# A change to a kernel

A Trainium2 kernel in raw Bass. Each change is traced through the code before it is run; then its result is given, and at the end why.

## The reference

~~~python
import jax, jax.numpy as jnp
from jax import lax
import numpy as np
D_MODEL = 1024
BATCH = 1
SEQ = 256
DEPTH = 2
N_MEM = 256
BRANCH_WIDTH = 512
N_BRANCH = 3
MLA_HEADS = 8
MLA_NOPE = 64
MLA_ROPE = 32
MLA_QK = MLA_NOPE + MLA_ROPE
MLA_V = BRANCH_WIDTH // MLA_HEADS
Q_RANK = 384
KV_RANK = 256
ROPE_THETA = 10000.0
Q_BLOCK = 128
SG_CHUNK = 128
SG_GROUPS = 4
SG_WIDTH = BRANCH_WIDTH
X_HEADS = 4
X_HEAD_DIM = BRANCH_WIDTH // X_HEADS
D_FF = 2688
N_EXPERTS = 8
TOP_K = 2
D_FF_EXPERT = 3584
N_DENSE = (DEPTH + 1) // 2
N_MOE = DEPTH // 2
EPS = 1e-6
P_DQ = Q_RANK
P_DKV = KV_RANK
P_KR = MLA_ROPE
P_SG = 2 * SG_WIDTH
P_XQ = X_HEADS * X_HEAD_DIM
P_GATE = N_BRANCH * D_MODEL
P_TOTAL = P_DQ + P_DKV + P_KR + P_SG + P_XQ + P_GATE
SPLITS = [P_DQ, P_DQ + P_DKV, P_DQ + P_DKV + P_KR, P_DQ + P_DKV + P_KR + P_SG,
          P_DQ + P_DKV + P_KR + P_SG + P_XQ]
kernel_name = 'hybrid_mla_sgmlp_mem_moe_encoder'
def rmsnorm(x, g):
    xf = x.astype(jnp.float32)
    y = xf * lax.rsqrt(jnp.mean(xf * xf, axis=-1, keepdims=True) + EPS)
    return (y * g.astype(jnp.float32)).astype(x.dtype)
def rope(t, positions):
    r = t.shape[-1]
    inv_freq = 1.0 / (ROPE_THETA ** (jnp.arange(0, r, 2, dtype=jnp.float32) / r))
    ang = positions.astype(jnp.float32)[..., None] * inv_freq
    cos = jnp.cos(ang)[:, :, None, :]
    sin = jnp.sin(ang)[:, :, None, :]
    tf = t.astype(jnp.float32)
    t1, t2 = tf[..., : r // 2], tf[..., r // 2:]
    out = jnp.concatenate([t1 * cos - t2 * sin, t1 * sin + t2 * cos], axis=-1)
    return out.astype(t.dtype)
def mla_branch(c_q_raw, c_kv_raw, k_r_raw, positions, g_q, g_kv, w_uq, w_uk, w_uv):
    b, s, _ = c_q_raw.shape
    c_q = rmsnorm(c_q_raw, g_q)
    q = (c_q @ w_uq).reshape(b, s, MLA_HEADS, MLA_QK)
    q = jnp.concatenate([q[..., :MLA_NOPE], rope(q[..., MLA_NOPE:], positions)], axis=-1)
    q = q * (MLA_QK ** -0.5)
    c_kv = rmsnorm(c_kv_raw, g_kv)
    k_nope = (c_kv @ w_uk).reshape(b, s, MLA_HEADS, MLA_NOPE)
    v = (c_kv @ w_uv).reshape(b, s, MLA_HEADS, MLA_V)
    k_rope = rope(k_r_raw[:, :, None, :], positions)
    k = jnp.concatenate([k_nope, jnp.broadcast_to(k_rope, (b, s, MLA_HEADS, MLA_ROPE))], axis=-1)
    qb = q.reshape(b, s // Q_BLOCK, Q_BLOCK, MLA_HEADS, MLA_QK).transpose(1, 0, 2, 3, 4)
    def attend(q_blk):
        sc = jnp.einsum('bqhd,bkhd->bhqk', q_blk, k).astype(jnp.float32)
        pr = jax.nn.softmax(sc, axis=-1).astype(v.dtype)
        return jnp.einsum('bhqk,bkhd->bqhd', pr, v)
    o = lax.map(attend, qb)
    return o.transpose(1, 0, 2, 3, 4).reshape(b, s, MLA_HEADS * MLA_V)
def spatial_gating_branch(z, g_v, w_s, b_s):
    b, s, _ = z.shape
    z = jax.nn.gelu(z)
    u, v = z[..., :SG_WIDTH], z[..., SG_WIDTH:]
    v = rmsnorm(v, g_v)
    vc = v.reshape(b, s // SG_CHUNK, SG_CHUNK, SG_GROUPS, SG_WIDTH // SG_GROUPS)
    sg = jnp.einsum('gij,bnjgc->bnigc', w_s, vc) + b_s.T[None, None, :, :, None]
    return u * sg.reshape(b, s, SG_WIDTH)
def memory_branch(q_raw, mem_n, w_mkv):
    b, s, _ = q_raw.shape
    q = q_raw.reshape(b, s, X_HEADS, X_HEAD_DIM) * (X_HEAD_DIM ** -0.5)
    kv = mem_n @ w_mkv
    m = kv.shape[1]
    k = kv[..., :BRANCH_WIDTH].reshape(b, m, X_HEADS, X_HEAD_DIM)
    v = kv[..., BRANCH_WIDTH:].reshape(b, m, X_HEADS, X_HEAD_DIM)
    sc = jnp.einsum('bshd,bmhd->bhsm', q, k).astype(jnp.float32)
    pr = jax.nn.softmax(sc, axis=-1).astype(v.dtype)
    return jnp.einsum('bhsm,bmhd->bshd', pr, v).reshape(b, s, BRANCH_WIDTH)
def swiglu(h, w1, w3, w2):
    return (jax.nn.silu(h @ w1) * (h @ w3)) @ w2
def moe_swiglu(h, w_router, w1, w3, w2):
    logits = (h @ w_router).astype(jnp.float32)
    top_v, top_i = lax.top_k(logits, TOP_K)
    wts = jax.nn.softmax(top_v, axis=-1)
    combine = jnp.sum(jax.nn.one_hot(top_i, N_EXPERTS, dtype=jnp.float32) * wts[..., None], axis=-2)
    combine = combine.astype(h.dtype)
    out = jnp.zeros_like(h)
    for e in range(N_EXPERTS):
        out = out + combine[..., e:e + 1] * swiglu(h, w1[e], w3[e], w2[e])
    return out
def setup_inputs(seed: int = 0) -> dict:
    key = jax.random.key(seed)
    ks = iter(jax.random.split(key, 40))
    f32 = jnp.float32
    def nrm(shape, fan_in):
        return jax.random.normal(next(ks), shape, f32) * (fan_in ** -0.5)
    def gain(shape):
        return 1.0 + 0.02 * jax.random.normal(next(ks), shape, f32)
    x = jax.random.normal(next(ks), (BATCH, SEQ, D_MODEL), f32)
    mem = jax.random.normal(next(ks), (BATCH, N_MEM, D_MODEL), f32)
    positions = jnp.broadcast_to(jnp.arange(SEQ, dtype=jnp.int32), (BATCH, SEQ))
    return {
        'x': x,
        'mem': mem,
        'positions': positions,
        'g_mix': gain((DEPTH, D_MODEL)),
        'w_in': nrm((DEPTH, D_MODEL, P_TOTAL), D_MODEL),
        'g_q': gain((DEPTH, Q_RANK)),
        'g_kv': gain((DEPTH, KV_RANK)),
        'w_uq': nrm((DEPTH, Q_RANK, MLA_HEADS * MLA_QK), Q_RANK),
        'w_uk': nrm((DEPTH, KV_RANK, MLA_HEADS * MLA_NOPE), KV_RANK),
        'w_uv': nrm((DEPTH, KV_RANK, MLA_HEADS * MLA_V), KV_RANK),
        'g_sg': gain((DEPTH, SG_WIDTH)),
        'w_s': nrm((DEPTH, SG_GROUPS, SG_CHUNK, SG_CHUNK), SG_CHUNK),
        'b_s': gain((DEPTH, SG_GROUPS, SG_CHUNK)),
        'g_mem': gain((D_MODEL,)),
        'w_mkv': nrm((DEPTH, D_MODEL, 2 * BRANCH_WIDTH), D_MODEL),
        'w_br': nrm((DEPTH, N_BRANCH, BRANCH_WIDTH, D_MODEL), BRANCH_WIDTH),
        'b_gate': 0.02 * jax.random.normal(next(ks), (DEPTH, N_BRANCH, D_MODEL), f32),
        'w_out': nrm((DEPTH, D_MODEL, D_MODEL), D_MODEL),
        'g_ffn': gain((DEPTH, D_MODEL)),
        'dense_w1': nrm((N_DENSE, D_MODEL, D_FF), D_MODEL),
        'dense_w3': nrm((N_DENSE, D_MODEL, D_FF), D_MODEL),
        'dense_w2': nrm((N_DENSE, D_FF, D_MODEL), D_FF),
        'w_router': nrm((N_MOE, D_MODEL, N_EXPERTS), D_MODEL),
        'moe_w1': nrm((N_MOE, N_EXPERTS, D_MODEL, D_FF_EXPERT), D_MODEL),
        'moe_w3': nrm((N_MOE, N_EXPERTS, D_MODEL, D_FF_EXPERT), D_MODEL),
        'moe_w2': nrm((N_MOE, N_EXPERTS, D_FF_EXPERT, D_MODEL), D_FF_EXPERT),
        'g_final': gain((D_MODEL,)),
    }
def reference(x, mem, positions, g_mix, w_in, g_q, g_kv, w_uq, w_uk, w_uv, g_sg, w_s, b_s,
              g_mem, w_mkv, w_br, b_gate, w_out, g_ffn, dense_w1, dense_w3, dense_w2,
              w_router, moe_w1, moe_w3, moe_w2, g_final):
    b, s, d = x.shape
    mem_n = rmsnorm(mem, g_mem)
    for l in range(DEPTH):
        h = rmsnorm(x, g_mix[l])
        p = h @ w_in[l]
        c_q, c_kv, k_r, z_sg, q_x, gate_logits = jnp.split(p, SPLITS, axis=-1)
        y_a = mla_branch(c_q, c_kv, k_r, positions, g_q[l], g_kv[l], w_uq[l], w_uk[l], w_uv[l])
        y_b = spatial_gating_branch(z_sg, g_sg[l], w_s[l], b_s[l])
        y_c = memory_branch(q_x, mem_n, w_mkv[l])
        ys = jnp.stack([y_a, y_b, y_c], axis=2)
        yd = jnp.einsum('bsnw,nwd->bsnd', ys, w_br[l])
        gates = jax.nn.sigmoid(gate_logits.reshape(b, s, N_BRANCH, d) + b_gate[l])
        x = x + jnp.sum(gates * yd, axis=2) @ w_out[l]
        h = rmsnorm(x, g_ffn[l])
        if l % 2 == 0:
            j = l // 2
            x = x + swiglu(h, dense_w1[j], dense_w3[j], dense_w2[j])
        else:
            j = l // 2
            x = x + moe_swiglu(h, w_router[j], moe_w1[j], moe_w3[j], moe_w2[j])
    return rmsnorm(x, g_final)
_drawn_inputs = setup_inputs
def setup_inputs(seed=0):
    import zlib
    import numpy as np
    out = dict(_drawn_inputs(seed))
    spreads = {}
    factors = {'g_q': 6.596,
     'g_kv': 5.954,
     'g_sg': 9.946,
     'g_mem': 8.0,
     'b_gate': 4.501,
     'g_final': 7.881,
     'b_s': 7.286,
     'g_ffn': 3.768}
    for name, (base, spread) in spreads.items():
        noise = np.random.default_rng([zlib.crc32(name.encode()), seed]).standard_normal(out[name].shape)
        drawn = base * np.exp(spread * noise) if base else spread * noise
        out[name] = __import__('jax').numpy.asarray(drawn.astype(out[name].dtype))
    for name, factor in factors.items():
        out[name] = (out[name] * factor).astype(out[name].dtype)
    return out
~~~

## The kernel

This version passes the check below. Parts that the changes do not touch are left out, as marked.

~~~python
from contextlib import ExitStack
import numpy as np
import concourse.bass as bass
from concourse import mybir
F32 = mybir.dt.float32
F32R = mybir.dt.float32r
I32 = mybir.dt.int32
U32 = mybir.dt.uint32
ALU = mybir.AluOpType
ACT = mybir.ActivationFunctionType
AX_X = mybir.AxisListType.X
P = 128
CAP = 128
# ... lines 14 to 19 left out
HALF = 512
# ... lines 21 to 23 left out
    def __init__(self, bank, use, per=0):
        self.bank, self.use, self.per = bank, use, per
def plan_psum(depth, heads, x_heads, fcd, nblk):
    groups, used, turn = {}, [0] * 8, [0]
    def take(name, bank=None, among=(0, 1, 2, 3, 6, 7)):
        if bank is None:
            bank = among[turn[0] % len(among)]
            turn[0] += 1
        used[bank] += 1
        groups[name] = Group(bank, used[bank])
# ... lines 34 to 36 left out
    for l in range(depth):
# ... lines 38 to 71 left out
        if l % 2 == 0:
# ... lines 73 to 76 left out
            for n in range(4):
                take(("y", l, n), bank=4 + n)
            turn[0] = 0
        else:
# ... lines 81 to 88 stand in the diff
                inside.append(("e1", b, 2 * (b % 2)))
# ... lines 90 to 99 stand in the diff
            for name, n, bank in inside:
                groups[name, n].per = used[bank] - start[bank]
# ... lines 102 to 115 left out
    for kind in ("qT", "kT"):
# ... lines 117 to 127 left out
def build(nc, x, mem, positions, g_mix, w_in, g_q, g_kv, w_uq, w_uk, w_uv, g_sg, w_s, b_s, g_mem,
          w_mkv, w_br, b_gate, w_out, g_ffn, dense_w1, dense_w3, dense_w2, w_router, moe_w1, moe_w3,
          moe_w2, g_final, out):
    DEPTH, D, PT = w_in.shape
    SEQ = x.shape[1]
    QR, KVR = g_q.shape[1], g_kv.shape[1]
    SG = g_sg.shape[1]
    G = w_s.shape[1]
    NBR, BW = w_br.shape[1], w_br.shape[2]
    NOPE, ROPE, H, XH = 64, 32, 8, 4
    QK = NOPE + ROPE
    FD, FE, NE = dense_w1.shape[2], moe_w1.shape[3], moe_w1.shape[1]
    T, KD = SEQ // P, D // P
    KB = BW // P
    FCD, FCM = FD // P, FE // P
    BD, BM = 2, 4
    ND, NM = -(-FCD // BD), FCM // BM
# ... lines 145 to 149 left out
    JOBS = NE * (-(-SEQ // CAP))
# ... lines 151 to 153 left out
    with ExitStack() as ctx:
        def sb(name, shape, dt=F32):
            return ctx.enter_context(nc.sbuf_tensor(name, shape, dt))
        def sem(name):
            return ctx.enter_context(nc.semaphore(name))
# ... lines 159 to 164 left out
        x_sb = sb("x_sb", [P, T, D])
        hn = sb("hn", [P, T, D])
        hT = [sb(f"hT_{i}", [P, KD, SEQ], F32R) for i in ("hi", "lo")]
        mT = [sb(f"mT_{i}", [P, KD, SEQ], F32R) for i in ("hi", "lo")]
        yT = [sb(f"yT_{i}", [P, 2, KB, SEQ], F32R) for i in ("hi", "lo")]
        cqkv = sb("cqkv", [P, T, QR + KVR + ROPE])
        cT = sb("cT", [P, 5, SEQ])
        sgv = sb("sgv", [P, T * SG])
        qxT = sb("qxT", [P, XH, SEQ])
        mkT = sb("mkT", [P, XH, SEQ])
        mv = sb("mv", [P, T, BW])
        pbuf = sb("pbuf", [P, T * D])
# ... lines 177 to 183 stand in the diff
        half_gate = sb("half_gate", [P, DEPTH * NBR * KD])
        inv_freq = sb("inv_freq", [P, ROPE // 2])
        pos_i = sb("pos_i", [P, T], I32)
# ... lines 187 to 199 left out
        logits = sb("logits", [P, T, NE])
        top_v = sb("top_v", [P, T, 8])
        top_i = sb("top_i", [P, T, 8], U32)
        top_f = sb("top_f", [P, T, 8])
# ... lines 204 to 212 stand in the diff
        q_sb = scratch[:, 0:T * H * QK].rearrange("p (t h d) -> p t h d", t=T, h=H)
        k_sb = scratch[:, 1536:1536 + T * H * QK].rearrange("p (t h d) -> p t h d", t=T, h=H)
        v_sb = scratch[:, 3072:3072 + T * BW].rearrange("p (t c) -> p t c", t=T)
        qT = scratch[:, 4096:4096 + H * SEQ].rearrange("p (h s) -> p h s", h=H)
# ... lines 217 to 219 left out
        junk, pT_flat = pbuf[:, 0:2 * HALF], pbuf[:, 2 * HALF:]
# ... lines 221 to 236 left out
        g32_d = pT_flat[:, 0:2 * SEQ].rearrange("p (n s) -> p n s", n=2)
        gated_d = [v[:, :, 0:BD, :] for v in yT]
        silu_m = junk.rearrange("p (n s) -> p n s", n=2)
# ... lines 240 to 253 stand in the diff
                        ("kv", DEPTH * 2), ("sg", DEPTH * G), ("gate", DEPTH * NBR * KD)):
            c_of[name] = at
# ... lines 256 to 271 left out
        consts = sem("consts")
# ... lines 273 to 276 left out
        hn_ready = sem("hn_ready")
# ... lines 278 to 289 left out
        silu_ready = sem("silu_ready")
        gap_ready = sem("gap_ready")
# ... lines 292 to 305 stand in the diff
            return w[r0:r1, c0:c1].rearrange("(k p) c -> p k c", p=P)
        pieces, nth_piece = [], {}
# ... lines 308 to 356 left out
        def e_source(kind, b, half, e, shift=0):
            if kind == "w2":
                r0 = (b * BM + half * BM // 2) * P
                src = moe_w2[0, shift:, :, :][e, r0:r0 + BM // 2 * P, :]
            else:
                w = moe_w1 if kind == "w1" else moe_w3
                src = w[0, shift:, :, :][e, half * D // 2:(half + 1) * D // 2, b * BM * P:(b + 1) * BM * P]
# ... lines 364 to 370 left out
        PER_E = len(e_pieces)
# ... lines 372 to 385 left out
        def full(eng, name, j=0):
            reached(eng, name, j)
            return banks[groups[name].bank]
        def read(eng, name, j=0):
            g = groups[name]
            eng.wait_ge(bank_free[g.bank], g.use + g.per * j)
        def free(ins, name):
            ins.then_inc(bank_free[groups[name].bank], 1)
# ... lines 394 to 401 left out
        def room(name, after=0):
            limit = marks[name][0] + after
            for m, n in enumerate(split_order):
                key, slot = pieces[n][:2]
# ... lines 406 to 416 left out
        def job_room(name, after=0):
            limit = marks[name][0] + after
            return sum(1 for i in range(PER_E + EARLY)
                       if i < SPLIT or marks[("e_piece",) + e_pieces[i - SPLIT]][0] < limit)
        block = ctx.enter_context(nc.Block())
        @block.gpsimd
        def _(pool):
            nc.gpsimd.memset(ident[:, :], 0.0).then_inc(pool_step, 1)
            pool.wait_ge(pool_step, 1)
            nc.gpsimd.affine_select(out=ident[:, :], in_=ident[:, :], compare_op=ALU.not_equal, fill=1.0,
                                    base=0, pattern=[[-1, P]], channel_multiplier=1).then_inc(consts, 1)
# ... lines 428 to 433 left out
            pool.dma_start(pos_i[:, :], positions[0].rearrange("(t p) -> p t", p=P),
                           allow_slow_non_contiguous=True).then_inc(pos_in, 16)
            pool.dma_start(wrt[:, :, :], w_router[0].rearrange("(k p) e -> p k e", p=P)).then_inc(router_in, 16)
            for tile in (lower, ones):
                nc.gpsimd.memset(tile[:, :], 1.0).then_inc(pool_step, 1)
            for i in range(ROPE // 2):
                f = np.float32(1.0) / np.power(np.float32(10000.0), np.float32(2 * i) / np.float32(ROPE))
                nc.gpsimd.memset(inv_freq[:, i:i + 1], float(f)).then_inc(pool_step, 1)
# ... lines 442 to 454 stand in the diff
            def mark(ins, *names):
                nonlocal count
                count += 1
                ins.then_inc(products, 1)
                if recording:
                    for name in names:
                        marks[name] = [count, 0]
            def claim(name, j=0):
                g = groups[name]
                if g.use > 1:
                    pe.wait_ge(bank_free[g.bank], g.use - 1 + g.per * j)
                return banks[g.bank]
# ... lines 467 to 488 left out
            def tok(t):
                return slice(t * P, (t + 1) * P)
            pe.wait_ge(consts, 1)
# ... lines 492 to 512 left out
            for l in range(DEPTH):
                def token_major(name, src, norm=None):
                    bs = None
                    for k in range(2):
                        w = weight((name, l, k), KD // 2)
                        width = w[0].shape[2]
# ... lines 519 to 703 left out
                if l % 2 == 0:
                    def up(b_):
                        w1 = weight(("w1", l, b_), KD)
                        last = min(BD, FCD - b_ * BD) - 1
                        for cc in range(last + 1):
# ... lines 709 to 714 left out
                            w3 = weight(("w3", l, b_), KD)
# ... lines 716 to 751 left out
            pe.wait_ge(consts, N_CONST)
            pe.wait_ge(mask_ready, 1)
            b = claim(("rank", l))
            nc.tensor.matmul(b[:, 0:NE], lower[:, :], mask[:, 0, :], start=True, stop=True)
            nc.tensor.matmul(b[:, NE:2 * NE], ones[:, :], mask[:, 0, :], start=True, stop=False)
            nc.tensor.matmul(b[:, NE:2 * NE], lower[:, :], mask[:, 1, :], start=False, stop=True)
# ... lines 758 to 775 stand in the diff
                    pe.wait_ge(lo_ready, E0 + i + 1 + PER_E * j)
                    return [w[:, (E0 + i) % SPLIT, :].rearrange("p (k c) -> p k c", k=2 if kind == "w2" else 4)
                            for w in (whi, wlo)]
                def up(kind, name, b_):
                    b = claim((name, b_), j)
# ... lines 781 to 787 stand in the diff
                def hidden_T(b_):
                    read(pe, ("e3", b_), j)
                    b = claim(("eT", b_), j)
# ... lines 791 to 793 left out
                def down(b_):
                    read(pe, ("eT", b_), j)
                    for half in range(2):
# ... lines 797 to 806 left out
                        mark(ins, ("e_piece", "w2", b_, half), *([("ey", 1)] if last else []))
                for b_ in range(NM):
                    up("w1", "e1", b_)
# ... lines 810 to 836 stand in the diff
            recording = False
# ... lines 838 to 840 left out
            overflow = pe.value_load(more[0:1, 0:1], min_val=0, max_val=1)
            with pe.If(overflow > 0):
                with pe.Fori(NE, JOBS) as j:
                    job(j)
        @block.sync
        def _(sp):
            last_in = {}
            def wait_slot(slot, scratch):
                if slot in last_in:
                    old = pieces[last_in[slot]]
                    if old[3] is None:
                        reached(sp, old[0])
                    else:
                        sp.wait_ge(lo_ready, old[3] + 1)
                if scratch is not None:
                    read(sp, ("o", scratch, T - 1))
            for t in range(T):
                sp.dma_start(hn[:, t, :], mem[0, t * P:(t + 1) * P, :]).then_inc(mem_in[t], 16)
            for n, (key, slot, parts, n_split) in enumerate(pieces):
                if n == MIX_RAW:
                    sp.dma_start(x_sb[:, :, :], x[0].rearrange("(t p) c -> p t c", p=P)).then_inc(x_in, 16)
                wait_slot(slot, key[1] if slot >= MIX_RAW and n_split is not None else None)
                offset = 0
                for src in parts:
                    chunks, width = src.shape[1], src.shape[2]
                    dst = raw[:, slot, offset:offset + chunks * width].rearrange("p (k c) -> p k c", k=chunks)
                    sp.dma_start(dst, src).then_inc(raw_in[slot], 16)
                    offset += chunks * width
                last_in[slot] = n
            def job_loads(j, e, last):
                for i in range(EARLY, PER_E + EARLY):
                    slot = i % RAW
                    sp.wait_ge(lo_ready, E0 + i - RAW + 1 + PER_E * j)
                    if i < PER_E:
                        src = e_source(*e_pieces[i], e)
                    else:
                        src = e_source(*e_pieces[i - PER_E], 0 if last else e, 0 if last else 1)
                    dst = raw[:, slot, :].rearrange("p (k c) -> p k c", k=src.shape[1])
                    sp.dma_start(dst, src).then_inc(raw_in[slot], 16)
# ... lines 880 to 883 left out
            sp.dma_start(gf_row, g_final.partition_broadcast(P)).then_inc(gf_in, 16)
            sp.wait_ge(flag_ready, 1)
            overflow = sp.value_load(more[0:1, 0:1], min_val=0, max_val=1)
# ... lines 887 to 890 left out
            for t in range(T):
                sp.wait_ge(y_final, t + 1)
                sp.dma_start(out[0, t * P:(t + 1) * P, :], hn[:, t, :]).then_inc(stored, 16)
            sp.wait_ge(stored, 16 * T)
        @block.scalar
        def _(act):
# ... lines 897 to 899 left out
            def hi_parts(m_end):
                nonlocal n_hi
                for m in range(n_hi, m_end):
                    n = split_order[m]
                    raw_wait(act, n)
                    if m >= SPLIT:
                        reached(act, ("piece",) + pieces[split_order[m - SPLIT]][0])
                    nc.scalar.activation(whi[:, m % SPLIT, 0:floats(n)], raw[:, pieces[n][1], 0:floats(n)],
                                         ACT.Copy).then_inc(hi_ready, 1)
                n_hi = max(n_hi, m_end)
            def own_squares():
                if n_sq:
                    act.wait_ge(squares, n_sq)
            def square(src, width, col):
                nonlocal n_sq
                own_squares()
                nc.scalar.activation(junk[:, 0:width], src, ACT.Square,
                                     accum_out=sumsq[:, col:col + 1]).then_inc(squares, 1)
                n_sq += 1
            def half_square(t, n):
                square(x_sb[:, t, n * HALF:(n + 1) * HALF], HALF, 6 + 2 * t + n)
# ... lines 921 to 929 left out
            for l in range(DEPTH):
# ... lines 931 to 1006 left out
                for step in steps:
# ... lines 1008 to 1033 left out
                    elif kind == "mo":
                        b = full(act, name)
                        nc.scalar.activation(yT[0][:, 1, step[1], :], b[:, 0:SEQ], ACT.Copy).then_inc(y_hi, 1)
# ... lines 1037 to 1043 left out
                for n in range(2):
                    b = full(act, ("oT", l, n))
                    nc.scalar.activation(yT[0][:, 0, 2 * n:2 * n + 2, :].rearrange("p h s -> p (h s)"), b[:, :],
                                         ACT.Copy).then_inc(y_hi, 1)
# ... lines 1048 to 1059 left out
                if l == DEPTH - 1:
                    act.wait_ge(router_in, 16)
                    nc.scalar.activation(router[0][:, :, 0:NE], wrt[:, :, :], ACT.Copy).then_inc(router_hi, 1)
# ... lines 1063 to 1065 left out
                if l % 2 == 0:
                    for t in range(T):
                        act.dma_start(hn[:, t, :], mem[0, t * P:(t + 1) * P, :]).then_inc(mem_in[t], 16)
                    for c in range(FCD):
                        if c == MEM_AT:
                            hi_parts(room(("up", l, c - 1), 1))
                            norm_hi(3 * l + 3, mT, c_of["mem"])
                        hi_parts(room(("up", l, c)))
# ... lines 1074 to 1081 stand in the diff
            def rows_T(name, n, j):
                b = full(act, name, j)
                for c in range(4):
# ... lines 1085 to 1092 stand in the diff
                    nonlocal n_hi
                    for i in range(n_hi, i_end):
                        act.wait_ge(raw_in[i % RAW], 16 * (PER_E // RAW) * j + (e_base[i % RAW] + 16 * (i // RAW + 1)))
                        reached(act, ("e_piece",) + e_pieces[i - SPLIT], j if i >= SPLIT else j - 1)
                        nc.scalar.activation(whi[:, (E0 + i) % SPLIT, :], raw[:, i % RAW, :],
                                             ACT.Copy).then_inc(hi_ready, 1)
                    n_hi = max(n_hi, i_end)
                def hidden_hi(b_):
                    hi_parts(job_room(("eT", b_)))
                    b = full(act, ("eT", b_), j)
                    nc.scalar.activation(gated_m[0][:, b_ % 2, :], b[:, :], ACT.Copy).then_inc(g_hi, 1)
                for b_ in range(NM):
# ... lines 1105 to 1108 left out
                    else:
                        read(act, ("e3", NM - 1 - b_), j - 1)
# ... lines 1111 to 1128 stand in the diff
            act.wait_ge(flag_ready, 1)
            overflow = act.value_load(more[0:1, 0:1], min_val=0, max_val=1)
# ... lines 1131 to 1139 stand in the diff
            def link(ins):
                nonlocal n_step
                n_step += 1
                ins.then_inc(dve_step, 1)
                dve.wait_ge(dve_step, n_step)
# ... lines 1145 to 1161 left out
            def lo_parts(m_end):
                nonlocal n_lo
                for m in range(n_lo, m_end):
                    n = split_order[m]
                    size = floats(n)
                    dve.wait_ge(hi_ready, m + 1)
                    V.tensor_tensor(wlo[:, m % SPLIT, 0:size], raw[:, pieces[n][1], 0:size],
                                    whi[:, m % SPLIT, 0:size].bitcast(F32), ALU.subtract).then_inc(lo_ready, 1)
                n_lo = max(n_lo, m_end)
            def normalise(i):
                row_scales(i)
                for t in range(T):
                    V.tensor_scalar(hn[:, t, :], x_sb[:, t, :], rin[:, 6 + t:7 + t], None,
                                    ALU.mult).then_inc(hn_ready, 1)
            def normalise_memory(loads):
                for t in range(T):
                    dve.wait_ge(mem_in[t], 16 * loads)
                    V.tensor_scalar(hn[:, t, :], hn[:, t, :], rin[:, 8 + t:9 + t], None, ALU.mult).then_inc(hn_ready, 1)
# ... lines 1180 to 1223 left out
            for l in range(DEPTH):
# ... lines 1225 to 1386 left out
                for n in range(2):
                    b = full(dve, ("oT", l, n))
                    dve.wait_ge(y_hi, l * (XH + 2) + XH + n + 1)
                    part = [v[:, 0, 2 * n:2 * n + 2, :].rearrange("p h s -> p (h s)") for v in yT]
# ... lines 1391 to 1394 left out
                for n in range(2):
                    for t in range(T):
# ... lines 1397 to 1399 left out
                        xs = x_sb[:, t, n * HALF:(n + 1) * HALF]
# ... lines 1401 to 1405 left out
                if l == DEPTH - 1:
                    dve.wait_ge(router_hi, 1)
                    V.tensor_tensor(router[1][:, :, 0:NE], wrt[:, :, :], router[0][:, :, 0:NE].bitcast(F32),
                                    ALU.subtract).then_inc(router_lo, 1)
# ... lines 1410 to 1412 left out
                if l % 2 == 0:
                    for c in range(FCD):
# ... lines 1415 to 1421 left out
                        b = banks[groups["up", l, c].bank]
                        g = g32_d[:, c % 2, :]
                        part = [v[:, c // BD % 2, c % BD, :] for v in gated_d]
# ... lines 1425 to 1434 stand in the diff
            b = full(dve, ("logits", l))
            free(V.tensor_copy(logits[:, :, :].rearrange("p t e -> p (t e)"), b[:, 0:T * NE]), ("logits", l))
# ... lines 1437 to 1441 left out
            V.tensor_tensor(gap[:, 0, :], top_v[:, :, 1], top_v[:, :, 0], ALU.subtract).then_inc(gap_ready, 1)
            dve.wait_ge(consts, N_CONST)
# ... lines 1444 to 1447 left out
            V.tensor_tensor(mask[:, :, :], hot[:, 0, :, :], hot[:, 1, :, :], ALU.add).then_inc(mask_ready, 1)
            dve.wait_ge(mask_ready, 1)
            dve.wait_ge(gap_exp, 1)
# ... lines 1451 to 1477 stand in the diff
                dve.wait_ge(rows_hi, nth)
                for c in range(4):
                    part = [v[:, n, c * CAP:(c + 1) * CAP] for v in hselT]
                    ins = V.scalar_tensor_tensor(out=part[1], in0=b[:, c * CAP:(c + 1) * CAP],
# ... lines 1482 to 1492 stand in the diff
                    nonlocal n_lo
                    for i in range(n_lo, i_end):
                        s = (E0 + i) % SPLIT
                        dve.wait_ge(hi_ready, PER_E * j + (E0 + i + 1))
                        V.tensor_tensor(wlo[:, s, :], raw[:, i % RAW, :], whi[:, s, :].bitcast(F32),
                                        ALU.subtract).then_inc(lo_ready, 1)
                    n_lo = max(n_lo, i_end)
# ... lines 1500 to 1505 left out
                for b_ in range(NM):
# ... lines 1507 to 1509 left out
                    lo_parts(job_room(("e3", b_)))
# ... lines 1511 to 1541 stand in the diff
            dve.wait_ge(flag_ready, 1)
            overflow = dve.value_load(more[0:1, 0:1], min_val=0, max_val=1)
# ... lines 1544 to 1549 stand in the diff
                V.scalar_tensor_tensor(out=hn[:, t, :], in0=x_sb[:, t, :], scalar=rin[:, 6 + t:7 + t], in1=gf_row,
                                       op0=ALU.mult, op1=ALU.mult).then_inc(y_final, 1)
# ... lines 1552 to 1554 left out
def kernel(**inputs):
# ... lines 1556 to 1559 left out
    for name in _INS:
        a = np.ascontiguousarray(inputs[name])
        arrays[f"in_{name}"] = a
        args.append(nc.dram_tensor(f"in_{name}", a.shape, mybir.dt.from_np(a.dtype), kind="ExternalInput").ap())
    args.append(nc.dram_tensor("out", inputs["x"].shape, F32, kind="ExternalOutput").ap())
    build(nc, *args)
    return run_bass_kernel_spmd(nc, [arrays], core_ids=[0]).results[0]["out"]
~~~

## The check

Each version is built for the chip and then run in the instruction-level simulator with its race detector on. The run must end, and the outputs must be finite and agree with the reference within bounds. A version can fail by a data race, a semaphore race, a deadlock, NaN or inf, wrong values, a read of memory that it has not written, or a refusal by the build. The simulator fills memory that was never written with NaN and refuses most reads of bytes that still belong to an earlier tile.

## Change 1, to the kernel above

~~~diff
--- before.py
+++ after.py
@@ -81,8 +81,8 @@
             take(("logT", l), bank=6)
             take(("logits", l), bank=7)
             take(("rank", l), bank=6)
-            take(("gather0", l, 0), bank=7)
-            take(("gather0", l, 1), bank=6)
+            take(("rows0", l, 0), bank=7)
+            take(("rows0", l, 1), bank=6)
             start = list(used)
             inside = []
             for b in range(nblk):
@@ -90,10 +90,7 @@
                 if b:
                     inside.append(("eT", b - 1, 2 * ((b - 1) % 2)))
                 inside.append(("e3", b, 2 * (b % 2) + 1))
-                if b == 0:
-                    inside.append(("selT", 0, 3))
-            inside += [("gather", 0, 7), ("eT", nblk - 1, 0), ("gather", 1, 6), ("ey", 0, 4), ("ey", 1, 5)]
-            inside += [("scatter", n, n) for n in range(4)]
+            inside += [("rows", 0, 7), ("eT", nblk - 1, 0), ("rows", 1, 6), ("ey", 0, 4), ("ey", 1, 5)]
             for name, n, bank in inside:
                 used[bank] += 1
                 groups[name, n] = Group(bank, used[bank])
@@ -177,7 +174,6 @@
         ident = sb("ident", [P, P])
         lower = sb("lower", [P, P])
         ones = sb("ones", [P, P])
-        iota_cap = sb("iota_cap", [P, CAP])
         iota_e = sb("iota_e", [P, NE])
         n_vec = 2 * DEPTH * KD + DEPTH * (3 + 2 + G) + DEPTH * NBR * KD
         cols = sb("cols", [P, n_vec + KD])
@@ -204,9 +200,9 @@
         gap = sb("gap", [P, 4, T])
         hot = sb("hot", [P, 2, T, NE])
         mask = sb("mask", [P, T, NE])
-        comb = sb("comb", [P, T, JOBS + 8])
-        rank = sb("rank", [P, T, JOBS + 8])
-        cur = sb("cur", [P, 2, T])
+        place = sb("place", [P, T, NE])
+        slot_f = sb("slot_f", [P, 2, T])
+        slot_i = sb("slot_i", [P, 2, T], I32)
         most = sb("most", [P, 2])
         more = sb("more", [P, 1], I32)
         scratch = raw[:, MIX_RAW:, :].rearrange("p n c -> p (n c)")
@@ -240,14 +236,14 @@
         g32_m = pT_flat.rearrange("p (n s) -> p n s", n=2)
         gated_m = [v[:, :, 0:2, :].rearrange("p n a s -> p n (a s)") for v in yT]
         hselT = [v[:, :, 2:4, :].rearrange("p n a s -> p n (a s)") for v in yT]
-        hT_flat = [v[:, :, :].rearrange("p k s -> p (k s)") for v in hT]
-        y_part = [v[:, 0:D] for v in hT_flat]
-        sel = hT_flat[0][:, D:D + T * CAP].rearrange("p (t s) -> p t s", t=T)
-        selT = hT_flat[0][:, D + T * CAP:D + 2 * T * CAP].rearrange("p (t s) -> p t s", t=T)
+        row_in_slot = cqkv[:, :, :].rearrange("p t c -> p (t c)")[:, 0:D]
+        y_slot = sgv[:, :]
+        picked = [hn, pbuf[:, :].rearrange("p (t c) -> p t c", t=T)]
+        rows_by_slot = nc.dram_tensor("rows_by_slot", [JOBS + 1, CAP, D], F32, kind="Internal").ap()
+        y_by_slot = nc.dram_tensor("y_by_slot", [JOBS, CAP, D], F32, kind="Internal").ap()
         router = [v[:, :, :, :].rearrange("p n k s -> p (n k s)")[:, 0:KD * P].rearrange("p (k e) -> p k e", k=KD)
                   for v in yT]
         logT = qxT[0:NE, 0, :]
-        hn_part = [v[:, :, :].rearrange("p k s -> p (k s)").rearrange("p (t c) -> p t c", t=T) for v in mT]
         gf_row = mkT[:, :, :].rearrange("p k s -> p (k s)")
         at, c_of = 0, {}
         for name, n in (("mix", DEPTH * KD), ("ffn", DEPTH * KD), ("q", DEPTH * 3),
@@ -292,14 +288,15 @@
         gap_exp = sem("gap_exp")
         mask_ready = sem("mask_ready")
         flag_ready = sem("flag_ready")
-        ey_hi = sem("ey_hi")
+        slots_known = sem("slots_known")
+        dispatched = sem("dispatched")
+        slots_moved = sem("slots_moved")
+        all_stored = sem("all_stored")
+        picked_in = [sem(f"picked_in{t}") for t in range(T)]
+        x_final = sem("x_final")
         router_hi = sem("router_hi")
         router_lo = sem("router_lo")
-        hn_hi = sem("hn_hi")
-        hn_lo = sem("hn_lo")
         y_hi = sem("y_hi")
-        cur_ready = sem("cur_ready")
-        sel_ready = sem("sel_ready")
         y_final = sem("y_final")
         def rows(w, c0, c1, r0=0, r1=None):
             r1 = w.shape[0] if r1 is None else r1
@@ -442,13 +439,23 @@
             pool.wait_ge(pool_step, 3)
             nc.gpsimd.affine_select(out=lower[:, :], in_=lower[:, :], compare_op=ALU.is_gt, fill=0.0,
                                     base=0, pattern=[[1, P]], channel_multiplier=-1).then_inc(consts, 1)
-            nc.gpsimd.iota(iota_cap[:, :], pattern=[[1, CAP]], base=0, channel_multiplier=0,
-                           allow_small_or_imprecise_dtypes=True).then_inc(consts, 1)
             nc.gpsimd.iota(iota_e[:, :], pattern=[[1, NE]], base=0, channel_multiplier=0,
                            allow_small_or_imprecise_dtypes=True).then_inc(consts, 1)
-            nc.gpsimd.memset(rank[:, :, :], -1.0).then_inc(consts, 1)
-            nc.gpsimd.memset(comb[:, :, :], 0.0).then_inc(consts, 1)
-        N_CONST = 6
+            pool.wait_ge(slots_known, 1)
+            for t in range(T):
+                pool.wait_ge(hn_ready, T * (3 * DEPTH - 1) + t + 1)
+                for n in range(2):
+                    nc.gpsimd.indirect_dma_start(
+                        out=rows_by_slot.rearrange("j s d -> (j s) d"),
+                        out_offset=bass.IndirectOffsetOnAxis(ap=slot_i[:, n, t:t + 1], axis=0),
+                        in_=hn[:, t, :], in_offset=None).then_inc(dispatched, 16)
+            pool.wait_ge(all_stored, 1)
+            for t in range(T):
+                for n in range(2):
+                    nc.gpsimd.indirect_dma_start(
+                        out=picked[t][:, n, :], out_offset=None, in_=y_by_slot.rearrange("j s d -> (j s) d"),
+                        in_offset=bass.IndirectOffsetOnAxis(ap=slot_i[:, n, t:t + 1], axis=0)).then_inc(picked_in[t], 16)
+        N_CONST = 3
         @block.tensor
         def _(pe):
             count, recording = 0, True
@@ -758,18 +765,14 @@
             nc.tensor.matmul(b[:, 2 * NE:3 * NE], ones[:, :], mask[:, 0, :], start=True, stop=False)
             ins = nc.tensor.matmul(b[:, 2 * NE:3 * NE], ones[:, :], mask[:, 1, :], start=False, stop=True)
             mark(ins, ("rank", l))
-            def gather(name, n, j):
+            def slot_rows_T(name, n, j):
                 b = claim(name, j)
                 for c in range(4):
-                    for t in range(T):
-                        for a in range(2):
-                            ins = nc.tensor.matmul(b[:, c * CAP:(c + 1) * CAP], hn_part[a][:, t, tok(4 * n + c)],
-                                                   sel[:, t, :], start=(t + a == 0), stop=(t + a == T))
+                    ins = nc.tensor.transpose(b[:, c * CAP:(c + 1) * CAP], row_in_slot[:, tok(4 * n + c)], ident[:, :])
                 mark(ins, name)
-            pe.wait_ge(hn_lo, T)
-            pe.wait_ge(sel_ready, 1)
+            pe.wait_ge(slots_moved, 16)
             for n in range(2):
-                gather(("gather0", l, n), n, 0)
+                slot_rows_T(("rows0", l, n), n, 0)
             def job(j):
                 def e_weight(kind, b_, half):
                     i = e_at[kind, b_, half]
@@ -781,7 +784,7 @@
                     for half in range(2):
                         w = e_weight(kind, b_, half)
                         if name == "e1" and b_ == 0:
-                            read(pe, ("gather", half), j - 1)
+                            read(pe, ("rows", half), j - 1)
                         ins = acc3(b[:, :], lambda a, k: hselT[a][:, half, tok(k)], lambda a, k: w[a][:, k, :],
                                    range(4), half == 0, half == 1)
                         mark(ins, ("e_piece", kind, b_, half), *([(name, b_)] if half else []))
@@ -810,27 +813,13 @@
                     if b_:
                         hidden_T(b_ - 1)
                     up("w3", "e3", b_)
-                    if b_ == 0:
-                        b = claim(("selT", 0), j)
-                        for t in range(T):
-                            ins = nc.tensor.transpose(b[:, tok(t)], sel[:, t, :].bitcast(F32), ident[:, :])
-                        mark(ins, ("selT", 0))
                     if b_:
                         down(b_ - 1)
-                pe.wait_ge(sel_ready, j + 2)
-                gather(("gather", 0), 0, j)
+                pe.wait_ge(slots_moved, 32 * j + 32)
+                slot_rows_T(("rows", 0), 0, j)
                 hidden_T(NM - 1)
-                gather(("gather", 1), 1, j)
+                slot_rows_T(("rows", 1), 1, j)
                 down(NM - 1)
-                read(pe, ("selT", 0), j)
-                for n in range(2):
-                    read(pe, ("ey", n), j)
-                    for t in range(T):
-                        b = claim(("scatter", 2 * n + t), j)
-                        for a in range(2):
-                            ins = nc.tensor.matmul(b[:, :], selT[:, t, :], y_part[a][:, n * HALF:(n + 1) * HALF],
-                                                   start=(a == 0), stop=(a == 1))
-                        mark(ins, ("scatter", 2 * n + t))
             before, names = count, set(marks)
             with pe.Fori(0, NE) as j:
                 job(j)
@@ -1074,8 +1063,6 @@
                         b = full(act, ("up", l, c))
                         nc.scalar.activation(silu_d[:, c % 4, :], b[:, 0:SEQ], ACT.Silu).then_inc(silu_ready, 1)
                     hi_parts(room(("y", l, 0)))
-            for t in range(T):
-                nc.scalar.activation(hn_part[0][:, t, :], hn[:, t, :], ACT.Copy).then_inc(hn_hi, 1)
             act.wait_ge(gap_ready, 1)
             nc.scalar.activation(gap[:, 1, :], gap[:, 0, :], ACT.Exp).then_inc(gap_exp, 1)
             gain = c_of["ffn"] + (DEPTH - 1) * KD
@@ -1085,8 +1072,10 @@
                     ins = nc.scalar.activation(hselT[0][:, n, c * CAP:(c + 1) * CAP], b[:, c * CAP:(c + 1) * CAP],
                                                ACT.Copy, scale=cols[:, gain + 4 * n + c:gain + 4 * n + c + 1])
                 ins.then_inc(rows_hi, 1)
+            act.wait_ge(dispatched, 16 * 2 * T)
+            act.dma_start(row_in_slot, rows_by_slot[0]).then_inc(slots_moved, 16)
             for n in range(2):
-                rows_T(("gather0", DEPTH - 1, n), n, 0)
+                rows_T(("rows0", DEPTH - 1, n), n, 0)
             def expert(j):
                 n_hi = EARLY
                 def hi_parts(i_end):
@@ -1111,18 +1100,19 @@
                     free(nc.scalar.activation(silu_m[:, b_ % 2, :], b[:, :], ACT.Silu), ("e1", b_))
                     if b_:
                         hidden_hi(b_ - 1)
-                    else:
-                        hi_parts(job_room(("selT", 0)))
-                        b = full(act, ("selT", 0), j)
-                        free(nc.scalar.activation(selT.rearrange("p t s -> p (t s)"), b[:, 0:T * P],
-                                                  ACT.Copy), ("selT", 0))
+                    if b_ == 1:
+                        act.dma_start(row_in_slot, rows_by_slot[1:][j]).then_inc(slots_moved, 16)
                 hidden_hi(NM - 1)
                 for n in range(2):
-                    rows_T(("gather", n), n, j)
+                    rows_T(("rows", n), n, j)
                 hi_parts(job_room(("ey", 0)))
-                for n in range(2):
-                    b = full(act, ("ey", n), j)
-                    nc.scalar.activation(y_part[0][:, n * HALF:(n + 1) * HALF], b[:, :], ACT.Copy).then_inc(ey_hi, 1)
+                act.wait_ge(slots_moved, 32 * j + 32)
+                b = full(act, ("ey", 0), j)
+                ins = nc.scalar.activation(y_slot[:, 0:HALF], b[:, :], ACT.Copy)
+                free(ins, ("ey", 0))
+                for n in range(2):
+                    read(act, ("ey", n), j)
+                act.dma_start(y_by_slot[j], y_slot).then_inc(slots_moved, 16)
                 hi_parts(PER_E + EARLY)
             with act.Fori(0, NE) as j:
                 expert(j)
@@ -1131,9 +1121,13 @@
             with act.If(overflow > 0):
                 with act.Fori(NE, JOBS) as j:
                     expert(j)
-            for n in range(4):
-                read(act, ("scatter", n), overflow * (JOBS - NE) + (NE - 1))
-                half_square(n % 2, n // 2)
+                act.wait_ge(slots_moved, 16 * (2 * JOBS + 1))
+            act.wait_ge(slots_moved, 16 * (2 * NE + 1))
+            act.sem_inc(all_stored, 1)
+            for t in range(T):
+                act.wait_ge(x_final, t + 1)
+                for n in range(2):
+                    half_square(t, n)
         @block.vector
         def _(dve):
             n_step = 0
@@ -1425,10 +1419,6 @@
                         link(V.tensor_tensor(g, silu_d[:, c % 4, :], b[:, SEQ:2 * SEQ], ALU.mult))
                         link(V.tensor_copy(part[0], g))
                         free(V.tensor_tensor(part[1], g, part[0].bitcast(F32), ALU.subtract), ("up", l, c))
-            for t in range(T):
-                dve.wait_ge(hn_hi, t + 1)
-                V.tensor_tensor(hn_part[1][:, t, :], hn[:, t, :], hn_part[0][:, t, :].bitcast(F32),
-                                ALU.subtract).then_inc(hn_lo, 1)
             l = DEPTH - 1
             b = full(dve, ("logT", l))
             free(V.tensor_copy(logT, b[0:NE, 0:SEQ]), ("logT", l))
@@ -1451,27 +1441,22 @@
             link(V.tensor_scalar(gap[:, 2, :], gap[:, 1, :], 1.0, None, ALU.add))
             link(V.reciprocal(gap[:, 3, :], gap[:, 2, :]))
             link(V.tensor_tensor(gap[:, 2, :], gap[:, 1, :], gap[:, 3, :], ALU.mult))
-            for t in range(T):
-                link(V.tensor_scalar(comb[:, t, 0:NE], hot[:, 0, t, :], gap[:, 3, t:t + 1], None, ALU.mult))
-                link(V.scalar_tensor_tensor(out=comb[:, t, 0:NE], in0=hot[:, 1, t, :], scalar=gap[:, 2, t:t + 1],
-                                            in1=comb[:, t, 0:NE], op0=ALU.mult, op1=ALU.add))
-            for p in range(1, JOBS // NE):
-                ins = V.tensor_copy(comb[:, :, p * NE:(p + 1) * NE], comb[:, :, 0:NE])
-            link(ins)
             b = full(dve, ("rank", l))
             rk = logits[:, :, :]
             link(V.scalar_tensor_tensor(out=rk, in0=b[:, 0:T * NE].rearrange("p (t e) -> p t e", t=T), scalar=1.0,
                                         in1=mask[:, :, :], op0=ALU.add, op1=ALU.mult))
             free(V.tensor_reduce(most[:, 0:1], b[:, 2 * NE:3 * NE], AX_X, ALU.max), ("rank", l))
-            for p in range(JOBS // NE):
-                ins = V.tensor_scalar(rank[:, :, p * NE:(p + 1) * NE], rk, -1.0 - p * CAP, None, ALU.add)
-            link(ins)
+            over = place[:, :, :]
+            link(V.tensor_scalar(over, rk, float(CAP), float((NE - 1) * CAP), ALU.is_gt, ALU.mult))
+            link(V.scalar_tensor_tensor(out=over, in0=rk, scalar=-1.0, in1=over, op0=ALU.add, op1=ALU.add))
+            link(V.scalar_tensor_tensor(out=over, in0=iota_e[:, :].unsqueeze(1).broadcast_to([P, T, NE]),
+                                        scalar=float(CAP), in1=over, op0=ALU.mult, op1=ALU.add))
+            for n in range(2):
+                link(V.tensor_tensor(hot[:, n, :, :], hot[:, n, :, :], over, ALU.mult))
+            link(V.tensor_reduce(slot_f[:, :, :], hot[:, :, :, :], AX_X, ALU.add))
+            V.tensor_copy(slot_i[:, :, :], slot_f[:, :, :]).then_inc(slots_known, 1)
             read(dve, ("rank", l))
             V.tensor_scalar(more[:, :], most[:, 0:1], float(CAP), None, ALU.is_gt).then_inc(flag_ready, 1)
-            def select(j):
-                for t in range(T):
-                    ins = V.tensor_scalar(sel[:, t, :], iota_cap[:, :], cur[:, 0, t:t + 1], None, ALU.is_equal)
-                ins.then_inc(sel_ready, 1)
             gain = c_of["ffn"] + (DEPTH - 1) * KD
             def rows_T(name, n, j, nth):
                 b = full(dve, name, j)
@@ -1482,11 +1467,8 @@
                                                  scalar=cols[:, gain + 4 * n + c:gain + 4 * n + c + 1],
                                                  in1=part[0].bitcast(F32), op0=ALU.mult, op1=ALU.subtract)
                 free(ins, name)
-            V.tensor_copy(cur[:, 0, :], rank[:, :, 0]).then_inc(cur_ready, 1)
-            dve.wait_ge(cur_ready, 1)
-            select(0)
             for n in range(2):
-                rows_T(("gather0", l, n), n, 0, n + 1)
+                rows_T(("rows0", l, n), n, 0, n + 1)
             def expert(j):
                 n_lo = EARLY
                 def lo_parts(i_end):
@@ -1511,31 +1493,13 @@
                     b = full(dve, ("e3", b_), j)
                     read(dve, ("e1", b_), j)
                     free(V.tensor_tensor(g32_m[:, b_ % 2, :], silu_m[:, b_ % 2, :], b[:, :], ALU.mult), ("e3", b_))
-                    if b_ == 1:
-                        full(dve, ("selT", 0), j)
-                        V.tensor_copy(cur[:, 0, :], rank[:, :, bass.ds(j + 1, 1)].rearrange("p t o -> p (t o)")).then_inc(cur_ready, 1)
-                        V.tensor_copy(cur[:, 1, :], comb[:, :, bass.ds(j, 1)].rearrange("p t o -> p (t o)")).then_inc(cur_ready, 1)
-                        dve.wait_ge(cur_ready, 2 * j + 3)
-                        select(j + 1)
                 hidden_lo(NM - 1)
                 for n in range(2):
-                    rows_T(("gather", n), n, j, 2 * j + (n + 3))
-                lo_parts(job_room(("gather", 1)))
-                for n in range(2):
-                    b = full(dve, ("ey", n), j)
-                    dve.wait_ge(ey_hi, 2 * j + (n + 1))
-                    part = [v[:, n * HALF:(n + 1) * HALF] for v in y_part]
-                    free(V.tensor_tensor(part[1], b[:, :], part[0].bitcast(F32), ALU.subtract), ("ey", n))
-                for n in range(2):
-                    for t in range(T):
-                        if n + t == 1:
-                            lo_parts(job_room(("scatter", 0)))
-                        name = ("scatter", 2 * n + t)
-                        read(dve, name, j - 1)
-                        b = full(dve, name, j)
-                        xs = x_sb[:, t, n * HALF:(n + 1) * HALF]
-                        free(V.scalar_tensor_tensor(out=xs, in0=b[:, :], scalar=cur[:, 1, t:t + 1], in1=xs,
-                                                    op0=ALU.mult, op1=ALU.add), name)
+                    rows_T(("rows", n), n, j, 2 * j + (n + 3))
+                lo_parts(job_room(("rows", 1)))
+                dve.wait_ge(slots_moved, 32 * j + 32)
+                b = full(dve, ("ey", 1), j)
+                free(V.tensor_copy(y_slot[:, HALF:], b[:, :]), ("ey", 1))
                 lo_parts(PER_E + EARLY)
             with dve.Fori(0, NE) as j:
                 expert(j)
@@ -1544,6 +1508,15 @@
             with dve.If(overflow > 0):
                 with dve.Fori(NE, JOBS) as j:
                     expert(j)
+            for t in range(T):
+                dve.wait_ge(picked_in[t], 32)
+                for n in range(2):
+                    ins = V.scalar_tensor_tensor(out=x_sb[:, t, :], in0=picked[t][:, n, :],
+                                                 scalar=gap[:, 3 - n, t:t + 1], in1=x_sb[:, t, :],
+                                                 op0=ALU.mult, op1=ALU.add)
+                    if n == 0:
+                        link(ins)
+                ins.then_inc(x_final, 1)
             dve.wait_ge(gf_in, 16)
             row_scales(-1)
             for t in range(T):
~~~

### Trace

1. The hunks in order.
 - PSUM plan: `gather0`/`gather` become `rows0`/`rows` on banks 7 and 6; `selT` (bank 3) and `scatter` (banks 0-3) go.
 - SBUF: `iota_cap`, `comb`, `rank`, `cur` go; `place`, `slot_f`, `slot_i` come.
 - Views: `row_in_slot` over `cqkv`, `y_slot` over `sgv`, `picked` over `hn` and `pbuf`. New DRAM tensors are `rows_by_slot` [JOBS+1, CAP, D] and `y_by_slot` [JOBS, CAP, D].
 - Semaphores: `slots_known`, `dispatched`, `slots_moved`, `all_stored`, `picked_in[t]`, `x_final`.
 - Pool: four indirect scatters and four indirect gathers; `N_CONST` 6 to 3.
 - PE: transposes of `row_in_slot` replace selection matmuls; scatter matmuls go.
 - ACT: loads `rows_by_slot`, copies half of `ey`, stores `y_slot`, then takes the final squares.
 - DVE: slot arithmetic, the other half of `ey`, the final weighted add into `x_sb`.

2. Constants. Does 3 match? The increments left on `consts` are `ident`, `lower` and `iota_e`. The diff removes three (`iota_cap`, `rank`, `comb`), and 6 - 3 = 3. This agrees.

3. Slot arithmetic. `rk` is (rank + 1) times mask. `over` is 896 where rk > 128; then rk - 1 is added, then 128e. For expert 2 with rank 5 the slot is 2*128 + 5 = 261. For the 129th token of expert 2 it is 896 + 128 + 256 = 1280 = 10*128, the first row of block 10 = NE + 2. Each `hot[:, n]` picks one expert, and the sum over NE gives that slot in `slot_f`. All numbers are exact in fp32, and slots are unique, which the Trainium skill's DMA page requires of one scatter. Each dependent operation is `link`ed, and `slots_known` rides on the copy to int32. The indices are right.

4. Scatter source. The Pool waits `hn_ready` at 2*5 + t + 1, that is 11 then 12, the sixth normalisation, matching two layers of mix, ffn and memory normalisation. Four scatters raise `dispatched` by 64; ACT waits 16*2*2 = 64 before its first load. The order scatter, then load, is closed by a full completion count.

5. `slots_moved`. The first load gives 16. Job 0 loads block 1 at `b_ == 1` (32), and PE, ACT and DVE wait 32*0 + 32 = 32. Its store gives 48. In job 3, 16 + 96 = 112 stands before; its load gives 128 = 32*3 + 32. Can increments of an outstanding store and load mix? The threshold equals the sum of everything issued, so it is met only when all have landed. After eight jobs: 16 + 256 = 272 = 16*17, as waited; with overflow 16 + 512 = 528 = 16*33. The counts close.

6. `y_slot` and `row_in_slot` reuse. Writers of `y_slot` wait 32j+32, which includes the store of job j-1. The store is issued after `read(act, ("ey", n), j)` for both halves, whose frees sit on the ACT and DVE copies. The load at `b_ == 1` follows ACT's `rows_T` of the previous job, which waits on the transposes with `full`. Both are ordered.

7. Contents of `rows_by_slot`. Who writes all bytes of block 0 before `act.dma_start(row_in_slot, rows_by_slot[0])`? The name is new, so any writer must be in the diff. Only the indirect scatters write it: 2 choices for each of 256 tokens, 512 rows in all, scattered over eight experts. Blocks 0 to 7 hold 8*128 = 1024 rows. So at least 512 of those rows are never written. No memset, zero store or zeroed DRAM initialisation appears. The load takes all 128 rows, so it also reads the unused rows, which hold the simulator's NaN fill.

8. Following the NaN. With an average load of 64 rows per expert, expert 0 has about 64 NaN partitions in `row_in_slot`. PE transposes all 128 partitions into banks 7 and 6. ACT copies all 128 columns to `hselT[0]`, and DVE subtracts, so NaN stands in `hselT`. `up` then multiplies these as the stationary operand, giving NaN rows in `e1`, `e3`, `silu_m` and `g32_m`. In addition, job 7 loads `rows_by_slot[8]`, which is wholly unwritten when no expert overflows.

9. Does NaN reach the output? Slot rows stay separate through the matmuls if the transpose only moves data. If it multiplies by identity, as the Trainium skill's TensorE page describes (`out = in.T @ identity`), NaN*0 contaminates other slots. The earlier kernel selected rows by matmul with 0/1 `sel`, so unused slots were zeros; that supply of finite values is gone. Either way NaN occurs on the way, in instruction results on PE, ACT and DVE.

10. The final gathers. `all_stored` follows the full wait on stores, and `y_by_slot` rows picked are all written by their jobs. `hn` is free, since the scatters from it are complete. `picked_in[t]` at 32 covers two gathers. This is ordered.

11. The final squares. `half_square` writes `junk[:, 0:512]`, and `junk` is `pbuf[:, 0:1024]`. `picked[1][:, 0, :]` is also `pbuf[:, 0:1024]`. ACT starts t = 0 after `act.wait_ge(x_final, 1)`. At that time DVE may be waiting for `picked_in[1]`, or reading `picked[1][:, 0, :]` for t = 1. Does anything order them? `own_squares` orders ACT with itself only; the printed DVE lines for t = 1 do not wait on squares, and ACT does not wait for `x_final` 2 before square 0. So the ACT write overlaps the gather write and the DVE read unordered: a second fault, a data race, at the tail of the kernel.

12. Ranking. The unwritten rows are certain on every schedule for any routing, since 512 rows cannot fill 1024, and the load of block 0 comes before the first expert begins. The `junk` overlap is also real but comes after all jobs. The run should stop first on NaN on the way from never-written slot rows; a report of the `pbuf` race is the main alternative if intermediate NaN is tolerated.

Verdict before the run: it produces NaN or inf (chance of passing: 5 in 100).

### Result

The version produced NaN or inf.

~~~text
NonfiniteError: rows_by_slot has 60416 nan elements, 46.09375%
~~~

## Trying a fix

Step 7 found it: the 60416 NaN elements are 59 rows of 1024 in the 128-row block `rows_by_slot[0]`, 46.09375% of it, unwritten by the scatters. Every block needs finite rows before them. The `junk` overlap of step 11 is mended too.

~~~diff
--- before.py
+++ after.py
@@ -176,4 +176,5 @@
         ones = sb("ones", [P, P])
         iota_e = sb("iota_e", [P, NE])
+        zeros = sb("zeros", [P, CAP])
         n_vec = 2 * DEPTH * KD + DEPTH * (3 + 2 + G) + DEPTH * NBR * KD
         cols = sb("cols", [P, n_vec + KD])
@@ -290,4 +291,6 @@
         flag_ready = sem("flag_ready")
         slots_known = sem("slots_known")
+        zeros_set = sem("zeros_set")
+        cleared = sem("cleared")
         dispatched = sem("dispatched")
         slots_moved = sem("slots_moved")
@@ -442,4 +445,10 @@
             nc.gpsimd.iota(iota_e[:, :], pattern=[[1, NE]], base=0, channel_multiplier=0,
                            allow_small_or_imprecise_dtypes=True).then_inc(consts, 1)
+            nc.gpsimd.memset(zeros[:, :], 0.0).then_inc(zeros_set, 1)
+            pool.wait_ge(zeros_set, 1)
+            for b in range(JOBS + 1):
+                for c in range(D // CAP):
+                    pool.dma_start(rows_by_slot[b, :, c * CAP:(c + 1) * CAP], zeros[:, :]).then_inc(cleared, 16)
+                pool.wait_ge(cleared, 16 * (D // CAP) * (b + 1))
             pool.wait_ge(slots_known, 1)
             for t in range(T):
@@ -1126,5 +1135,5 @@
             act.sem_inc(all_stored, 1)
             for t in range(T):
-                act.wait_ge(x_final, t + 1)
+                act.wait_ge(x_final, T)
                 for n in range(2):
                     half_square(t, n)
~~~

All 17 blocks are zero before any scatter, by full completion counts, so unused slots stay finite, including block 8 in job 7. The 512-byte `zeros` tile replaces `iota_cap` in size. Waiting for `x_final` at T puts both squares after the last read of `pbuf`. The remaining risk is a checker that treats the four scatters as overlapping writes, or the final gathers as reading unwritten blocks of `y_by_slot`; a pass is still the likelier outcome. Chance of passing: 72 in 100.

The patched version passed the check.

The run confirms that zeroed blocks and the later squares suffice together; the second was not tested alone, and the patched version was not run on a chip. The patch cures the fault. Blocks 9 to 16 are read only on overflow. The message gives no block number: its percentage fits one block of 128 rows, and block 0 is inferred because it is loaded first. "Both squares" are four `half_square` calls, and those for t = 0 no longer overlap the second add. The wait after each block's clears is more order than the data needs, since one wait for all the clears would also put them before the scatters.

## Why change 1 failed

The deciding rule is the check's NaN fill: a DRAM row holds values only once something has written it, and a whole-block load reads every row. Before the change, 0/1 `sel` matmuls over finite `hn_part` rows gave zeros in empty slots. What a chip would hold there was not tried; empty slots are never gathered, so harm to the output is unclear.

The trace in hindsight. The forecast was right, and steps 3, 4 and 7 hold: unique slots, 512 rows into 1024, no zero store. Step 8's average of 64 unused rows is an estimate; the reported block had 59. Its path through `hselT` and `e1`, and with it step 9's NaN in results of PE, ACT and DVE, was not reached if the run stopped at the load, as is likely, and the stationary role rests on `acc3`, whose body is left out. Step 9 left the transpose question open, and no run settles it. Step 11's second fault was not reported by the first run; the patched version removes it by order, since its squares wait for `x_final` at T, but no run showed it alone.

To carry over. When a change swaps a selection matmul for a scatter into a fresh DRAM buffer that is read back in whole blocks, count the rows scattered against the rows read and find who writes the rest.
